# A change to a kernel

A Trainium2 kernel in raw Bass. Each change is traced through the code before it is run; then its result is given, and at the end why.

## The inputs

From the reference program:

~~~python
D_MODEL = 1024
BATCH = 1
SEQ = 512
DEPTH = 1
CHUNK = 128
N_SGU_GROUPS = 8
SGU_WIDTH = D_MODEL
SGU_GROUP_DIM = SGU_WIDTH // N_SGU_GROUPS
N_HEADS = 8
HEAD_DIM = 128
ATTN_WIDTH = N_HEADS * HEAD_DIM
Q_BLOCK = 128
D_FF = -(-8 * D_MODEL // (3 * 256)) * 256
EPS = 1e-6
_IN_SIZES = (SGU_WIDTH, SGU_WIDTH, ATTN_WIDTH, ATTN_WIDTH, ATTN_WIDTH, D_MODEL, D_MODEL, N_HEADS)
IN_WIDTH = sum(_IN_SIZES)
IN_SPLITS = tuple(int(s) for s in np.cumsum(_IN_SIZES)[:-1])
SC_WIDTH = D_MODEL // 4
SC_GROUPS = 4
SC_KERNEL = 3
SB_HEAD_DIM = 64
SB_HEADS = (D_MODEL // 4) // SB_HEAD_DIM
SB_WIDTH = SB_HEADS * SB_HEAD_DIM
SB_BLOCK = 128
SSM_INNER = D_MODEL // 2
SSM_HEAD_DIM = 64
SSM_HEADS = SSM_INNER // SSM_HEAD_DIM
SSM_GROUPS = 2
SSM_STATE = 64
SSM_CONV = 4
SSM_CHUNK = 256
SSM_CONV_DIM = SSM_INNER + 2 * SSM_GROUPS * SSM_STATE
N_BRANCH = 3
FFN_HIDDEN = -(-8 * D_MODEL // (3 * 256)) * 256
NORM_EPS = 1e-6
N_MOD = 6
IN_PROJ = sum(PROJ_SIZES)
def setup_inputs(seed=0):
    out = dict(first_inputs(seed))
    for name, value in second_inputs(seed + 1).items():
        if name != "x":
            out[name + "_2"] = value
    return out
def setup_inputs(seed=0):
    import zlib
    import numpy as np
    out = dict(_drawn_inputs(seed))
    spreads = {}
    factors = {'g_post_mix_2': 3.342,
     'g_pre_ffn_2': 2.841,
     'g_post_ffn_2': 3.59,
     'ssm_conv_b_2': 8.0,
     'ssm_a_log_2': 4.113,
     'ssm_d_2': 7.059,
     'ssm_norm_w_2': 8.0}
    for name, (base, spread) in spreads.items():
        noise = np.random.default_rng([zlib.crc32(name.encode()), seed]).standard_normal(out[name].shape)
        drawn = base * np.exp(spread * noise) if base else spread * noise
        out[name] = __import__('jax').numpy.asarray(drawn.astype(out[name].dtype))
    for name, factor in factors.items():
        out[name] = (out[name] * factor).astype(out[name].dtype)
    return out
~~~

## The kernel

This version passes the check below. Parts that the changes do not touch are left out, as marked.

~~~python
from contextlib import ExitStack
import numpy as np
import concourse.bass as bass
from concourse import mybir
F32 = mybir.dt.float32
F32R = mybir.dt.float32r
ALU = mybir.AluOpType
ACT = mybir.ActivationFunctionType
AX_X = mybir.AxisListType.X
P = 128
TOK = 512
NT = TOK // P
D = 1024
KD = D // P
FF = 2816
KF = FF // P
HEADS = 8
EPS = 1e-6
MASKED = -1e30
KB = 1024
U_COL, VS_COL, Q_COL, K_COL, VA_COL, GA_COL, GB_COL, F_COL = (D * n for n in range(8))
SC_COL, SBQ_COL, SBV_COL, Z_COL, XBC_COL, DT_COL, GATE_COL = 0, 768, 1280, 1536, 2048, 2816, 2824
SB_HEADS = 4
SSM_HD = 64
CONV_K, SHORT_K = 4, 3
PAD = CONV_K
STREAM = [
# ... lines 28 to 56 left out
UNITS, FIRST = lay_out_stream()
class Pace:
    def __init__(self, turn=None, units=0, rounds=0, mids=0, raw=(0, 0)):
        self.turn, self.units, self.rounds, self.mids, self.raw = turn, units, rounds, mids, raw
    def by(self, per_turn):
        return 0 if self.turn is None else self.turn * per_turn
STILL = Pace()
def pair_pace(turn):
    return Pace(turn, units=2, rounds=1, raw=(32, 32))
def chunk_pace(turn):
    return Pace(turn, units=2, rounds=1, mids=1, raw=(32, 32))
def down_pace(turn):
    return Pace(turn, units=6, rounds=1, mids=5, raw=(96, 96))
def merge_pace(turn):
    slot_of_branch = (FIRST["merge"] + 3) % 2
    return Pace(turn, units=4, rounds=2, raw=(80, 64) if slot_of_branch == 0 else (64, 80))
def build(nc, a, out):
    with ExitStack() as ctx:
        base = 16512
        def at(name, kb, shape, dt=F32):
            return nc.alloc_sbuf_tensor_at(name, shape, dt, offset=base + int(kb * KB))
        def sem(name):
            return ctx.enter_context(nc.semaphore(name))
# ... lines 80 to 82 left out
        h_hi = at("h_hi", 48, [P, KD, TOK], F32R)
        h_lo = at("h_lo", 64, [P, KD, TOK], F32R)
# ... lines 85 to 88 left out
        A = 96
# ... lines 90 to 137 left out
        M = 184
# ... lines 139 to 152 left out
        row_b = at("row_b", M + 18.5, [HEADS, TOK])
        silu_t = at("silu_t", M + 16.5, [P, 2, TOK])
        S0 = M + 20.5
        places = [S0]
        def small(name, n, dt=F32, parts=P):
            t = at(name, places[0], [parts, n], dt)
            places[0] += (n * 4 + 31) // 32 * 32 / KB
            return t
        wf = small("wf", 64)
        wf_hi = small("wf_hi", 64, F32R)
        wf_lo = small("wf_lo", 64, F32R)
        wf2 = small("wf2", 64)
        wf2_hi = small("wf2_hi", 64, F32R)
        wf2_lo = small("wf2_lo", 64, F32R)
        gain_1 = small("gain_1", KD)
        gain_2 = small("gain_2", KD)
        gain_3 = small("gain_3", KD)
        gain_4 = small("gain_4", KD)
        sgu_g = small("sgu_g", KD)
        bias_f = small("bias_f", 1)
        bias_dt = small("bias_dt", 1)
        a_log = small("a_log", 1)
        a_neg = small("a_neg", 1)
# ... lines 176 to 199 left out
        bank = ctx.enter_context(nc.psum_tensor("bank", [P, 8, 512], F32))
        def sems(*names):
            return [sem(n) for n in names]
# ... lines 203 to 207 left out
        consts, small_in, gain_1_in, x_again, wf_split = sems("consts", "small_in", "gain_1_in", "x_again", "wf_split")
# ... lines 209 to 216 left out
        row_mm, row_lin, row_ln, row_ready, rows_turned, cols_ready = sems(
            "row_mm", "row_lin", "row_ln", "row_ready", "rows_turned", "cols_ready")
# ... lines 219 to 234 left out
        def wait(eng, s, value):
            if not isinstance(value, int) or value > 0:
                eng.wait_ge(s, value)
        def wait_used(eng, n, pace=STILL):
            if n < 0:
                assert pace is STILL
                return
            kind, value = UNITS[n]["used"]
            if kind == "full":
                wait(eng, acc_full, value + pace.by(4 * pace.rounds))
            else:
                wait(eng, mid_used, value + pace.by(pace.mids))
        def wait_full(eng, n, b, pace=STILL):
            wait(eng, acc_full, UNITS[n]["full"] + b + 1 + pace.by(4 * pace.rounds))
        def wait_emptied(eng, n, b, pace=STILL):
            u = UNITS[n]
            wait(eng, emptied[2 * u["half"] + b], u["round"] + 1 + pace.by(pace.rounds))
        def ktiles(t, k, width):
            return t[:, :].rearrange("p (k c) -> p k c", c=width)[:, 0:k, :]
        class Chain:
            def __init__(self, eng, s):
                self.eng, self.sem, self.count, self.turn, self.each = eng, s, 0, None, 0
            def then(self, ins):
                self.count += 1
                ins.then_inc(self.sem, 1)
                self.wait()
            def wait(self):
                v = self.count if self.turn is None else self.count + self.turn * self.each
                self.eng.wait_ge(self.sem, v)
            def enter(self, turn, each):
                self.turn, self.each, self.first = turn, each, self.count
            def leave(self, turns):
                assert self.count - self.first == self.each
                self.count, self.turn = self.first + turns * self.each, None
# ... lines 269 to 272 left out
        WIDTH = [TOK - P * j for j in range(NT)]
        START = [sum(WIDTH[:j]) for j in range(NT)]
        ATT_TASKS = [(h, i) for h in range(HEADS) for i in range(NT)]
        SB_TASKS = [(h, j) for h in range(SB_HEADS) for j in reversed(range(NT))]
        SSD_TASKS = [(h, j) for h in range(HEADS) for j in range(NT)]
        SB_QUARTERS = [range(5 * s // 4, 5 * (s + 1) // 4) for s in range(len(SB_TASKS))]
        MOD_PAIRS = [(0, 1), (2, 3), (6, 7), (8, 9), (4, 5), (10, 11)]
        DVE_STEPS = ["m0 x0 m1 x1 m2 m3 n0 x2 n1 x3 n2 n3", "m0 x0 m1 x1 m2 x2 m3 x3 n0 n1 n2 n3",
                     "m0 x0 m1 x1 m2 n0 x2 m3 n1 x3 n2 n3", "m0 x0 m1 x1 m2 x2 m3 x3"]
        ACT_STEPS = ["q0 q1 s0 q2 n0 s1 q3 n1 s2 s3 n2 n3", "q0 q1 s0 q2 s1 q3 s2 n0 n1 s3 n2 n3",
                     "q0 q1 s0 q2 n0 s1 q3 n1 s2 s3 n2 n3", "q0 q1 q2 q3"]
        POOL_STEPS = ["p0 p1 r0 p2 r1 p3 r2 r3", "p0 p1 r0 p2 r1 p3 r2 r3", "p0 p1 r0 p2 r1 p3 r2 r3", "p0 p1 p2 p3"]
        def steps(order):
            return [(step[0], int(step[1])) for step in order.split()]
        HALVES = [slice(0, 512), slice(512, 1024)]
        POST_UNIT = [n_out + 3, n_dn + 11, n_out2 + 3, n_dn2 + 11]
        SMALL = 24
        block = ctx.enter_context(nc.Block())
        @block.sync
        def _(sp):
            def kview(name):
                return a[name][0].rearrange("(k p) n -> p k n", p=P)
            w_in, w_in2 = kview("w_in"), kview("w_in_2")
            def free(n, pace=STILL):
                wait(sp, lo_done, n - 1 + pace.by(pace.units))
            def load(n, dst, src):
                sp.dma_start(dst, src).then_inc(raw_in[UNITS[n]["slot"]], 16)
            def load_f(n, w, col, pace=STILL):
                free(n, pace)
                r = ktiles(raw[UNITS[n]["slot"]], 8, 256)
                for k in (0, 4):
                    load(n, r[:, k:k + 4, :], w[:, k:k + 4, bass.ds(col, 256)])
            def load_t(n, w, k0, col, pace):
                free(n, pace)
                kt = UNITS[n]["kt"]
                r = ktiles(raw[UNITS[n]["slot"]], kt, 512)
                for k in (0, kt // 2):
                    load(n, r[:, k:k + kt // 2, :], w[:, k0 + k:k0 + k + kt // 2, bass.ds(col, 512)])
            def stream_f(n0, w, col0, turns):
                with sp.Fori(0, turns) as i:
                    for j in range(2):
                        load_f(n0 + j, w, 512 * i + (col0 + 256 * j), pair_pace(i))
            def stream_t(n0, w, col0):
                with sp.Fori(0, 2) as c:
                    for j in range(2):
                        load_t(n0 + j, w, 4 * j, 512 * c + col0, chunk_pace(c))
            def stream_up(n0, wg, wu, up_col):
                with sp.Fori(0, KF // 2) as i:
                    for j in range(2):
                        free(n0 + j, pair_pace(i))
                        r = ktiles(raw[UNITS[n0 + j]["slot"]], 8, 256)
                        load(n0 + j, r[:, :, 0:P], wg[:, :, bass.ds(256 * i + P * j, P)])
                        load(n0 + j, r[:, :, P:2 * P], wu[:, :, bass.ds(256 * i + (up_col + P * j), P)])
            def stream_down(n0, w):
                with sp.Fori(0, 2) as c:
                    for j in range(6):
                        load_t(n0 + j, w, UNITS[n0 + j]["k0"], 512 * c, down_pace(c))
            def column(name):
                return a[name][0].rearrange("(k p) -> p k", p=P)
# ... lines 332 to 357 left out
            def next_gain(name, k):
                wait_emptied(sp, POST_UNIT[k - 1], 3)
                sp.dma_start(gain_row[:], a[name][0].partition_broadcast(P)).then_inc(gain_in, 16)
# ... lines 361 to 412 left out
        def _(gp):
            chain = Chain(gp, pool_chain)
            then = chain.then
            for t, keep, fill, step, mult, op in (
                    (ident_r, 1.0, 0.0, -1, 1, ALU.is_equal),
                    (mask_qk, 0.0, MASKED, -1, 1, ALU.is_ge),
                    (mask_st, 0.0, MASKED, 1, -1, ALU.is_ge),
                    (mask_strict, 0.0, MASKED, 1, -1, ALU.is_gt),
                    (one_st, 1.0, 0.0, 1, -1, ALU.is_ge),
                    (one_strict, 1.0, 0.0, 1, -1, ALU.is_gt),
                    (neg_suffix, -1.0, 0.0, -1, 1, ALU.is_ge)):
                then(gp.memset(mod_acc[:, 0, 0:P], keep))
                then(gp.affine_select(out=t[:], in_=mod_acc[:, 0, 0:P], compare_op=op, fill=fill, base=0,
                                      pattern=[[step, P]], channel_multiplier=mult))
            then(gp.tensor_tensor(head_sel[:], ident[:, 0:HEADS], ident[:, 32:32 + HEADS], ALU.add))
            then(gp.memset(ones[:], 1.0))
            then(gp.tensor_scalar(neg_ones[:], ones[:], -1.0, None, ALU.mult))
            then(gp.tensor_scalar(zeros_st[:], ones[:, 0:1], 0.0, None, ALU.mult))
            gp.memset(power[:], -0.5).then_inc(consts, 1)
            gp.wait_ge(consts, 1)
            def root(sq, t, ready):
                total = sq[:, t:t + 1]
                then(gp.tensor_scalar(total, total, sq[:, NT + t:NT + t + 1], EPS, ALU.add, ALU.add))
                gp.tensor_tensor(inv_rms[:, t:t + 1], total, power[:], ALU.pow).then_inc(ready, 1)
            def post_norm(k):
                for what, t in steps(POOL_STEPS[k]):
                    if what == "p":
                        gp.wait_ge(y_squared, 8 * k + NT + t + 1)
                        root(sq_y, t, y_root)
                    else:
                        gp.wait_ge(x_squared, 8 * (k + 1) + 2 * t + 2)
                        root(sq_x, t, x_root)
# ... lines 445 to 514 left out
        def _(act):
            then = Chain(act, act_chain).then
            def split(n, pace=STILL, part=None):
                if n >= len(UNITS):
                    return
                u = UNITS[n]
                s, size = u["slot"], 512 * u["kt"]
                wait(act, raw_in[s], u["raw"] + pace.by(pace.raw[s]))
                wait_used(act, n - 2, pace)
                cols = slice(0, size) if part is None else slice(size // 2 * part, size // 2 * (part + 1))
                ins = act.copy(w_hi[s][:, cols], raw[s][:, cols])
                if part != 0:
                    ins.then_inc(hi_done, 1)
            def square(dst, src, where):
                return act.activation(dst, src, ACT.Square, scale=float(D) ** -0.5, accum_out=where)
            def norm_rows(c, x, xn, t):
                act.wait_ge(x_root, NT * c + t + 1)
                act.activation(xn[:, t, 0:512], x[:, t, 0:512], ACT.Copy, scale=inv_rms[:, t:t + 1]).then_inc(xn_a_ready, 1)
            def hi_parts(c, gain, shift):
                if shift is not None:
                    act.wait_ge(mod_out, 2 * c - 2)
                for k in range(KD):
                    act.wait_ge(tr_ready, KD * c + k + 1)
                    g = gain[:, k:k + 1]
                    if shift is None:
                        ins = act.activation(h_hi[:, k, :], bank[:, 4 + k % 4, :], ACT.Copy, scale=g)
                    elif k % 2 == 0:
                        ins = act.activation(h_hi[:, k, :], bank[:, 4 + k % 4, :], ACT.Identity, bias=shift[:, k:k + 1], scale=g)
                    else:
                        if k > 1:
                            act.wait_ge(h_lo_done, KD * c + k - 1)
                        then(act.activation(h_tmp[:, 1, :], bank[:, 4 + k % 4, :], ACT.Identity, bias=shift[:, k:k + 1], scale=g))
                        ins = act.copy(h_hi[:, k, :], h_tmp[:, 1, :])
                    ins.then_inc(h_hi_done, 1)
            def post_norm(k, n0, units, y, xn, gain, shift):
                def square_bank(c, t):
                    wait_full(act, n0 + units * c + units - 1, t)
                    square(y[:, t, HALVES[c]], bank[:, t, :], sq_y[:, NT * c + t:NT * c + t + 1]).then_inc(y_squared, 1)
# ... lines 553 to 571 left out
            def take(n, b, dst, pace=STILL, func=ACT.Copy, scale=1.0):
                wait_full(act, n, b, pace)
                act.activation(dst, bank[:, 2 * UNITS[n]["half"] + b, :], func, scale=scale).then_inc(
                    emptied[2 * UNITS[n]["half"] + b], 1)
            def chunks(n0, y, func=ACT.Copy):
                with act.Fori(0, 2) as c:
                    pace = chunk_pace(c)
                    for j in range(2):
                        split(n0 + j + 1, pace)
                    for t in range(NT):
                        take(n0 + 1, t, y[:, t, bass.ds(512 * c, 512)], pace, func)
            def hidden(n0, which):
                act.preload_act_table(ACT.Silu)
                with act.Fori(0, KF // 2) as i:
                    pace = pair_pace(i)
                    for j in range(2):
                        n = n0 + j
                        split(n + 1, pace)
                        take(n, 0, silu_t[:, j, :], pace, ACT.Silu)
                        wait_emptied(act, n, 1, pace)
                        act.copy(act_hi[:, bass.ds(2 * i + j, 1), :].rearrange("p a n -> p (a n)"),
                                 bank[:, 4 + j, :]).then_inc(act_hi_done, 1)
            def softplus_tail():
                rb = row_b[0:HEADS, :]
                then(act.activation(rb, row_a[0:HEADS, :], ACT.Abs))
                then(act.activation(rb, rb, ACT.Exp, scale=-1.0))
                act.activation(rb, rb, ACT.Ln, bias=1.0).then_inc(row_ln, 1)
# ... lines 599 to 601 left out
                for half, cols in enumerate(HALVES):
                    square(xn_1[:, t, cols], x_in[:, t, cols], sq_x[:, NT * half + t:NT * half + t + 1]).then_inc(x_squared, 1)
                if t > 0:
                    norm_rows(0, x_in, xn_1, t - 1)
            norm_rows(0, x_in, xn_1, NT - 1)
            act.wait_ge(gain_1_in, 16)
            hi_parts(0, gain_1, None)
            split(n_q + 1)
            act.wait_ge(small_in, 16 * SMALL)
            act.copy(wf_hi[:], wf[:]).then_inc(wf_split, 1)
            act.copy(wf2_hi[:], wf2[:]).then_inc(wf_split, 1)
            act.activation(c_silu[:], c_col[:], ACT.Silu).then_inc(c_ready, 1)
            act.preload_act_table_set("natural_log_exp_and_others")
            then(act.activation(a_neg[0:HEADS, :], a_log[0:HEADS, :], ACT.Exp))
            for j in range(4):
                if j > 0:
                    split(n_q + j + 1)
                take(n_q + j, 0, q_t[:, 2 * j, :], STILL, ACT.Copy, float(P) ** -0.5)
            with act.Fori(0, 2) as i:
                pace = pair_pace(i)
                for j in range(2):
                    split(n_k + j + 1, pace)
                    dst = k_t[:, bass.ds(4 * i + 2 * j, 1), :]
                    take(n_k + j, 0, dst.rearrange("p a n -> p (a n)"), pace)
            act.wait_ge(row_lin, 1)
            softplus_tail()
            chunks(n_va, v_att)
            for s, (h, i) in enumerate(ATT_TASKS):
                n, w = n_g + h, P * (i + 1)
                act.wait_ge(max_ready, s + 1)
                wait(act, pt_ready, s - 1)
                act.activation(prob[:, s % 2, 0:w], bank[:, 4 + s % 2, 0:w], ACT.Exp, bias=neg_max[:, s % 2:s % 2 + 1],
                               accum_out=row_sum[:, s % 2:s % 2 + 1]).then_inc(prob_ready, 1)
                if i == 0:
                    if h > 0:
                        take(n - 1, 1, gates[:, 2 * h - 1, :], STILL, ACT.Tanh, 0.5)
# ... lines 638 to 661 left out
            for t in range(0, NT, 2):
                wait_full(act, n_v2, t)
                act.copy(v2[:, t, :], bank[:, t, 0:256]).then_inc(emptied[t], 1)
            act.preload_act_table_set("natural_log_exp_and_others")
            act.wait_ge(row_lin, 2)
            softplus_tail()
            split(n_x + 1)
# ... lines 669 to 692 left out
            for hp in range(2):
                act.wait_ge(av_done, 8 * (hp + 1))
                act.copy(sb_hi[:, hp, :], bank[:, 6 + hp, :]).then_inc(sb_hi_done, 1)
            act.preload_act_table(ACT.Silu)
            for c in range(6):
# ... lines 698 to 704 left out
            for s in range(8):
                g, j = divmod(s, NT)
                act.wait_ge(cb_ready, s + 1)
                act.copy(cb[:, g, START[j]:START[j] + WIDTH[j]], bank[:, 4 + s % 4, 0:WIDTH[j]]).then_inc(cb_done, 1)
            for s, (h, j) in enumerate(SSD_TASKS):
                w = WIDTH[j]
# ... lines 711 to 722 left out
            def gate_pair(n, g, pace):
                for f in range(2):
                    take(n, f, sig[:, 2 * g + f, :], pace, ACT.Sigmoid)
            def merged_hi_parts(pair, p, pace):
                for f in range(2):
                    act.wait_ge(m2_ready, 2 * pair + f + 1 + pace.by(2))
                    act.copy(m2_hi[:, bass.ds(2 * p + (2 * pair + f), 1), :].rearrange("p a n -> p (a n)"),
                             m2_tmp[:, f, :]).then_inc(m2_hi_done, 1)
            split(n_mg + 1)
            gate_pair(n_mg, 0, STILL)
            for c in range(2):
                act.wait_ge(short_done, c + 1)
                act.copy(sc_hi[:, c, :], sc_raw[:, 4 + c, PAD:PAD + TOK]).then_inc(sc_hi_done, 1)
            split(n_mg + 2)
            gate_pair(n_mg + 1, 1, STILL)
            split(n_mg + 3)
            for c in range(4):
                act.wait_ge(y_normed, c + 1)
                act.copy(ssm_hi[:, c, :], y_ssm[:, c, :]).then_inc(ssm_hi_done, 1)
            gate_pair(n_mg + 2, 2, STILL)
            split(n_mg + 4)
# ... lines 744 to 755 left out
        def _(dve):
            chain = Chain(dve, dve_chain)
            then = chain.then
            def split(n, pace=STILL, part=None):
                if n >= len(UNITS):
                    return
                u = UNITS[n]
                s, size = u["slot"], 512 * u["kt"]
                wait(dve, hi_done, n + 1 + pace.by(pace.units))
                cols = slice(0, size) if part is None else slice(size // 2 * part, size // 2 * (part + 1))
                ins = dve.tensor_tensor(w_lo[s][:, cols], raw[s][:, cols], w_hi[s][:, cols].bitcast(F32), ALU.subtract)
                if part != 0:
                    ins.then_inc(lo_done, 1)
            def take(n, b, dst, pace=STILL):
                wait_full(dve, n, b, pace)
                dve.tensor_copy(dst, bank[:, 2 * UNITS[n]["half"] + b, :]).then_inc(emptied[2 * UNITS[n]["half"] + b], 1)
            def norm_rows(c, x, xn, t):
                dve.wait_ge(x_root, NT * c + t + 1)
                dve.tensor_scalar(xn[:, t, 512:], x[:, t, 512:], inv_rms[:, t:t + 1], None, ALU.mult).then_inc(xn_b_ready, 1)
            def lo_parts(c, gain, shift):
                if shift is not None:
                    dve.wait_ge(mod_out, 2 * c - 2)
                for k in range(KD):
                    src = bank[:, 4 + k % 4, :]
                    dve.wait_ge(h_hi_done, KD * c + k + 1)
                    if shift is None:
                        dve.scalar_tensor_tensor(h_lo[:, k, :], src, gain[:, k:k + 1], h_hi[:, k, :].bitcast(F32),
                                                 ALU.mult, ALU.subtract).then_inc(h_lo_done, 1)
                    else:
                        if k % 2 == 0:
                            wait(dve, h_lo_done, KD * c + k - 1)
                            then(dve.tensor_scalar(h_tmp[:, 0, :], src, gain[:, k:k + 1], shift[:, k:k + 1], ALU.mult, ALU.add))
                        dve.tensor_tensor(h_lo[:, k, :], h_tmp[:, k % 2, :], h_hi[:, k, :].bitcast(F32),
                                          ALU.subtract).then_inc(h_lo_done, 1)
            def post_norm(k, n0, units, y, old, xn, gain, shift):
                def gain_bank(c, t):
                    dve.wait_ge(y_squared, 8 * k + NT * c + t + 1)
                    dve.tensor_tensor(y[:, t, HALVES[c]], bank[:, t, :], gain_row[:, HALVES[c]], ALU.mult).then_inc(emptied[t], 1)
# ... lines 794 to 803 left out
                for what, t in steps(DVE_STEPS[k]):
                    if what == "m":
                        gain_bank(1, t)
                    elif what == "x":
# ... lines 808 to 814 left out
                        for cols in HALVES:
                            dve.scalar_tensor_tensor(x_res[:, t, cols], y[:, t, cols], inv_rms[:, t:t + 1], old[:, t, cols],
                                                     ALU.mult, ALU.add).then_inc(x_added, 1)
                    else:
                        if k == 1:
# ... lines 820 to 823 left out
            def chunks(n0, y):
                with dve.Fori(0, 2) as c:
                    pace = chunk_pace(c)
                    for j in range(2):
                        split(n0 + j + 1, pace)
                    if y is not None:
                        for t in range(NT):
                            wait_emptied(dve, n0 + 1, t, pace)
                            ins = dve.bn_stats(bn6[:, bass.ds(6 * c + 12 * t, 6)], y[:, t, bass.ds(512 * c, 512)])
                        ins.then_inc(stats_done, 1)
            def hidden(n0, which):
                with dve.Fori(0, KF // 2) as i:
                    pace = pair_pace(i)
                    for j in range(2):
# ... lines 838 to 846 left out
                        dve.tensor_tensor(act_lo[:, m, :].rearrange("p a n -> p (a n)"), bank[:, 4 + j, :],
                                          act_hi[:, m, :].bitcast(F32).rearrange("p a n -> p (a n)"),
                                          ALU.subtract).then_inc(act_lo_done, 1)
            def mod_columns(pair, dst, scale):
                dve.wait_ge(mod_read, pair + 1)
                if scale:
                    ins = dve.scalar_tensor_tensor(dst[:], bank[:, 7, 0:KD], 1.0, dst[:], ALU.add, ALU.mult)
                else:
                    ins = dve.tensor_copy(dst[:], bank[:, 7, 0:KD])
                ins.then_inc(mod_out, 1)
            def mod_gate(pair, k, b):
                dve.wait_ge(gain_in, 16 * k)
                dve.wait_ge(mod_read, pair + 1)
                dve.tensor_tensor(gain_row[:, 0:512], gain_row[:, 0:512], bank[:, b, :], ALU.mult)
                dve.tensor_tensor(gain_row[:, 512:1024], gain_row[:, 512:1024], bank[:, b + 1, :], ALU.mult).then_inc(mod_out, 1)
            def split_rows(src, dst):
                then(dve.tensor_scalar(dst[:], h_hi[:, 0, :].bitcast(F32), 0.0, None, ALU.mult))
                then(dve.tensor_copy(dst[0:HEADS, :], src))
                dve.tensor_tensor(dst[32:32 + HEADS, :], src, dst[0:HEADS, :].bitcast(F32), ALU.subtract).then_inc(rows_split, 1)
            split(0)
            for t in range(NT):
                norm_rows(0, x_in, xn_1, t)
            dve.wait_ge(gain_1_in, 16)
            lo_parts(0, gain_1, None)
            dve.wait_ge(small_in, 16 * SMALL)
            dve.wait_ge(wf_split, 2)
            dve.tensor_tensor(wf_lo[:], wf[:], wf_hi[:].bitcast(F32), ALU.subtract)
            dve.tensor_tensor(wf2_lo[:], wf2[:], wf2_hi[:].bitcast(F32), ALU.subtract).then_inc(wf_split, 1)
            for n0, dst in ((n_q, q_t), (n_k, k_t)):
                with dve.Fori(0, 2) as i:
                    pace = pair_pace(i)
                    for j in range(2):
                        split(n0 + j + 1, pace)
                        d = dst[:, bass.ds(4 * i + (2 * j + 1), 1), :].rearrange("p a n -> p (a n)")
                        if n0 == n_q:
                            wait_full(dve, n0 + j, 1, pace)
                            b = 2 * UNITS[n0 + j]["half"] + 1
                            dve.tensor_scalar(d, bank[:, b, :], float(P) ** -0.5, None, ALU.mult).then_inc(emptied[b], 1)
                        else:
                            take(n0 + j, 1, d, pace)
            ra, rb = row_a[0:HEADS, :], row_b[0:HEADS, :]
            dve.wait_ge(row_mm, 1)
            dve.tensor_scalar(ra, bank[0:HEADS, 4, :], bias_f[0:HEADS, :], None, ALU.add).then_inc(row_lin, 1)
            dve.wait_ge(row_ln, 1)
            then(dve.scalar_tensor_tensor(ra, ra, 0.0, rb, ALU.min, ALU.subtract))
            then(dve.tensor_tensor_scan(rb, ra, ra, 0.0, ALU.add, ALU.bypass))
            then(dve.tensor_scalar(ra, rb, -1.0, None, ALU.mult))
            split_rows(ra, c_rows)
            chunks(n_va, None)
            for s in range(len(ATT_TASKS) + 3):
                if s >= 3 and ATT_TASKS[s - 3][1] == NT - 1:
                    dve.wait_ge(pv_done, s - 2)
                    dve.tensor_copy(q_t[:, ATT_TASKS[s - 3][0], :], bank[:, 7, :]).then_inc(head_out, 1)
                if s < len(ATT_TASKS):
                    h, i = ATT_TASKS[s]
                    w, b = P * (i + 1), s % 2
                    dve.wait_ge(score_ready, s + 1)
                    dve.tensor_reduce(neg_max[:, b:b + 1], bank[:, 4 + b, 0:w], AX_X, ALU.max, negate=True).then_inc(max_ready, 1)
# ... lines 905 to 924 left out
            for t in range(NT):
                dve.wait_ge(ln_root, t + 1)
                dve.tensor_scalar(v_sgu[:, t, :], v_sgu[:, t, :], mean_var[:, 2 * t:2 * t + 1], inv_rms[:, t:t + 1],
                                  ALU.subtract, ALU.mult).then_inc(v_normed, 1)
            dve.wait_ge(gated_b, KD)
            for f in range(KD):
# ... lines 931 to 940 left out
                then(dve.scalar_tensor_tensor(m, gates[:, f, :], 1.0, m, ALU.add, ALU.mult))
                dve.tensor_tensor(m, m, q_t[:, f, :], ALU.add).then_inc(merged, 1)
                dve.wait_ge(merged_hi, f + 1)
                dve.scalar_tensor_tensor(mrg_lo[:, f, :], m, 0.5, mrg_hi[:, f, :].bitcast(F32), ALU.mult,
                                         ALU.subtract).then_inc(merged_lo, 1)
            post_norm(0, n_out, 2, y_out, x_in, xn_2, gain_2, None)
            hidden(n_up, 0)
# ... lines 948 to 955 left out
                else:
                    take(n_qk2 + j, 1, qk2[:, 3, :])
            split(n_v2 + 1)
            for t in range(1, NT, 2):
                wait_full(dve, n_v2, t)
                dve.tensor_copy(v2[:, t, :], bank[:, t, 0:256]).then_inc(emptied[t], 1)
            mod_columns(2, shift_col[1], False)
            dve.memset(xbc_raw[:, :, 0:PAD], 0.0).then_inc(pads_zero, 1)
            dve.wait_ge(row_mm, 2)
            dve.tensor_scalar(ra, bank[0:HEADS, 4, :], bias_dt[0:HEADS, :], None, ALU.add).then_inc(row_lin, 1)
            dve.wait_ge(row_ln, 2)
            then(dve.scalar_tensor_tensor(ra, ra, 0.0, rb, ALU.max, ALU.add))
            then(dve.tensor_scalar(rb, ra, a_neg[0:HEADS, :], -1.0, ALU.mult, ALU.mult))
            dve.tensor_tensor_scan(rb, rb, rb, 0.0, ALU.add, ALU.bypass).then_inc(row_ready, 1)
            split(n_x + 1)
            dve.wait_ge(pads_zero, 1)
            def convolve(c, k):
                o = PAD - (CONV_K - 1) + k
                x, w, out_c = xbc_raw[:, c, o:o + TOK], conv_w[:, 6 * k + c:6 * k + c + 1], xs_t[:, c, :]
                if k == CONV_K - 1:
                    wait_emptied(dve, n_x + c // 2, 0)
                    then(dve.tensor_scalar(out_c, x, w, conv_b[:, c:c + 1], ALU.mult, ALU.add))
                elif k > 0:
                    then(dve.scalar_tensor_tensor(out_c, x, w, out_c, ALU.mult, ALU.add))
                else:
                    dve.scalar_tensor_tensor(out_c, x, w, out_c, ALU.mult, ALU.add).then_inc(conv_even, 1)
            for s in range(len(SB_TASKS) + 2):
                if s < len(SB_TASKS):
# ... lines 984 to 990 left out
                    then(dve.tensor_copy(sp_hi[:, j_cols], sp))
                    dve.tensor_tensor(sp_lo[:, j_cols], sp, sp_hi[:, j_cols].bitcast(F32), ALU.subtract).then_inc(sp_ready, 1)
                if 3 <= s < 15:
                    convolve(2 * ((s - 3) // CONV_K), CONV_K - 1 - (s - 3) % CONV_K)
# ... lines 995 to 1002 left out
            for hp in range(2):
                dve.wait_ge(sb_hi_done, hp + 1)
                dve.tensor_tensor(sb_lo[:, hp, :], bank[:, 6 + hp, :], sb_hi[:, hp, :].bitcast(F32), ALU.subtract).then_inc(sb_lo_done, 1)
            dve.wait_ge(rows_turned, 1)
            dve.tensor_copy(dt_col[:], bank[:, 5, 0:NT * HEADS])
# ... lines 1008 to 1019 left out
            def gate_z(c):
                dve.wait_ge(z_silu, c + 1)
                dve.wait_ge(y_pair, c + 1)
                dve.tensor_tensor(y_ssm[:, c, :], y_ssm[:, c, :], z_t[:, c, :], ALU.mult).then_inc(y_gated, 1)
            for s, (h, j) in enumerate(SSD_TASKS):
# ... lines 1025 to 1037 left out
                if s % 8 == 2 and s > 8:
                    finish_pair = (s - 8) // 8
                    dve.wait_ge(ys_done, 8 * (finish_pair + 1))
                    dve.scalar_tensor_tensor(y_ssm[:, finish_pair, :], xs_t[:, finish_pair, :], d_col[:, finish_pair:finish_pair + 1],
                                             bank[:, 6 + finish_pair % 2, :], ALU.mult, ALU.add).then_inc(y_pair, 1)
                    gate_z(finish_pair)
            dve.wait_ge(ys_done, len(SSD_TASKS))
            dve.scalar_tensor_tensor(y_ssm[:, 3, :], xs_t[:, 3, :], d_col[:, 3:4], bank[:, 7, :], ALU.mult, ALU.add).then_inc(y_pair, 1)
            gate_z(3)
            take(n_sc + 2, 1, sc_raw[:, 5, PAD:PAD + TOK])
# ... lines 1048 to 1061 left out
            for c in range(2):
                dve.wait_ge(sc_hi_done, c + 1)
                dve.tensor_tensor(sc_lo[:, c, :], sc_raw[:, 4 + c, PAD:PAD + TOK], sc_hi[:, c, :].bitcast(F32), ALU.subtract).then_inc(sc_lo_done, 1)
            dve.wait_ge(ss_ready, 1)
            dve.tensor_scalar(ms_ssm[:], bank[:, 4, 0:2 * NT], 1.0 / 256, EPS, ALU.mult, ALU.add).then_inc(ms2_ready, 1)
            split(n_mg + 2)
            dve.wait_ge(rr_ready, 1)
# ... lines 1069 to 1077 left out
            for c in range(4):
                dve.wait_ge(ssm_hi_done, c + 1)
                dve.tensor_tensor(ssm_lo[:, c, :], y_ssm[:, c, :], ssm_hi[:, c, :].bitcast(F32), ALU.subtract).then_inc(ssm_lo_done, 1)
            def merge(n, pair, p, pace):
                for g in range(3):
                    for f in range(2):
                        wait_emptied(dve, n + g, f, pace)
                for f in range(2):
# ... lines 1086 to 1092 left out
                    wait_emptied(dve, n + 3, f, pace)
                    dve.tensor_tensor(m, m, ga, ALU.add).then_inc(m2_ready, 1)
                for f in range(2):
                    dve.wait_ge(m2_hi_done, 2 * pair + f + 1 + pace.by(2))
                    t = bass.ds(2 * p + (2 * pair + f), 1)
                    dve.tensor_tensor(m2_lo[:, t, :].rearrange("p a n -> p (a n)"), m2_tmp[:, f, :],
                                      m2_hi[:, t, :].bitcast(F32).rearrange("p a n -> p (a n)"), ALU.subtract).then_inc(m2_lo_done, 1)
            split(n_mg + 4)
            merge(n_mg, 0, 0, STILL)
# ... lines 1102 to 1112 left out
        def _(pe):
            def three_passes(o, st_hi, st_lo, mv_hi, mv_lo, first, last):
                pe.matmul(o, st_hi, mv_hi, start=first, stop=False)
                pe.matmul(o, st_hi, mv_lo, start=False, stop=False)
                return pe.matmul(o, st_lo, mv_hi, start=False, stop=last)
            def feature_part(n, f, k):
                u = UNITS[n]
                hi, lo = ktiles(w_hi[u["slot"]], 8, 256), ktiles(w_lo[u["slot"]], 8, 256)
                fs = slice(P * f, P * f + P)
                ins = three_passes(bank[:, 2 * u["half"] + f, :], hi[:, k, fs], lo[:, k, fs], h_hi[:, k, :], h_lo[:, k, :],
                                   k == 0, k == KD - 1)
                if k == KD - 1:
                    ins.then_inc(acc_full, 1)
            def feature_tile(n, f, pace=STILL, ks=range(KD)):
                u = UNITS[n]
                if ks[0] == 0:
                    wait(pe, lo_done, n + 1 + pace.by(pace.units))
                    wait(pe, emptied[2 * u["half"] + f], u["round"] + pace.by(pace.rounds))
                for k in ks:
                    feature_part(n, f, k)
            def quarter(n, q):
                feature_tile(n, q // 2, ks=range(4 * (q % 2), 4 * (q % 2) + 4))
            def f_pairs(n0, turns, c=None, xn=None):
                if c is not None:
                    first_tile(c, xn, n0)
                    feature_tile(n0, 1)
                    for f in range(2):
                        feature_tile(n0 + 1, f)
                    n0, turns = n0 + 2, turns - 1
                with pe.Fori(0, turns) as i:
                    for j in range(2):
                        for f in range(2):
                            feature_tile(n0 + j, f, pair_pace(i))
            def token_unit(n, x_hi, x_lo, k0, first, last, pace, width=512):
                u = UNITS[n]
                kt = 8 if width == 256 else u["kt"]
                hi, lo = ktiles(w_hi[u["slot"]], kt, width), ktiles(w_lo[u["slot"]], kt, width)
                wait(pe, lo_done, n + 1 + pace.by(pace.units))
                for t in range(NT):
                    ts = slice(P * t, P * t + P)
                    if first:
                        wait(pe, emptied[t], u["round"] + pace.by(pace.rounds))
                    for k in range(kt):
                        ins = three_passes(bank[:, t, 0:width], x_hi[:, k0 + k, ts], x_lo[:, k0 + k, ts],
                                           hi[:, k, :], lo[:, k, :], first and k == 0, last and k == kt - 1)
                    if last:
                        ins.then_inc(acc_full, 1)
                if not last:
                    ins.then_inc(mid_used, 1)
            def chunks(n0, x_hi, x_lo, there=None):
                with pe.Fori(0, 2) as c:
                    for j in range(2):
                        if there is not None:
                            pe.wait_ge(there, 4 * j + 4)
                        token_unit(n0 + j, x_hi, x_lo, 4 * j, j == 0, j == 1, chunk_pace(c))
            def down(n0, which):
                with pe.Fori(0, 2) as c:
                    for j in range(6):
                        u = UNITS[n0 + j]
                        pe.wait_ge(act_lo_done, KF * which + u["k0"] + u["kt"])
                        token_unit(n0 + j, act_hi, act_lo, u["k0"], j == 0, j == 5, down_pace(c))
            def turn_ktile(xn, k):
                for t in range(NT):
                    ins = pe.transpose(bank[:, 4 + k % 4, P * t:P * t + P], xn[:, t, P * k:P * k + P], ident[:])
                ins.then_inc(tr_ready, 1)
# ... lines 1178 to 1183 left out
                            ins.then_inc(tr_ready, 1)
                wait(pe, lo_done, n + 1)
                wait(pe, emptied[2 * UNITS[n]["half"]], UNITS[n]["round"])
                pe.wait_ge(xn_b_ready, NT * c + NT)
                for k in range(KD):
                    pe.wait_ge(h_lo_done, KD * c + k + 1)
                    feature_part(n, 0, k)
                    if k < 4:
                        turn_ktile(xn, k + 4)
            def narrow(hi, lo):
                for k in range(KD):
                    ks = slice(8 * k, 8 * k + 8)
                    ins = three_passes(bank[0:HEADS, 4, :], hi[:, ks], lo[:, ks], h_hi[:, k, :], h_lo[:, k, :],
                                       k == 0, k == KD - 1)
                ins.then_inc(row_mm, 1)
            def mod_columns(pair):
                pe.wait_ge(mod_summed, 2 * pair + 2)
                for q in range(KD):
                    ins = pe.matmul(bank[:, 7, q:q + 1], mod_acc[:, q // 4, P * (q % 4):P * (q % 4) + P], ones[:, 0:1],
                                    start=True, stop=True)
                ins.then_inc(mod_read, 1)
            def mod_gate(pair, b):
                pe.wait_ge(mod_summed, 2 * pair + 2)
                for w in range(2):
                    ins = pe.matmul(bank[:, b + w, :], ones[:], mod_acc[:, w, :], start=True, stop=True)
                ins.then_inc(mod_read, 1)
            def head_row(h):
                return head_sel[:, h:h + 1].to_broadcast([P, P])
            pe.wait_ge(consts, 1)
            f_pairs(n_q, 2, c=0, xn=xn_1)
            f_pairs(n_k, 2)
            pe.wait_ge(wf_split, 3)
            narrow(wf_hi, wf_lo)
            chunks(n_va, h_hi, h_lo)
            for f in range(2):
                for n in (n_q + 2, n_q + 3, n_k + 2, n_k + 3):
                    wait_emptied(pe, n, f)
            for t in range(NT):
                wait_emptied(pe, n_va + 3, t)
            pe.wait_ge(rows_split, 1)
            for s in range(len(ATT_TASKS) + 2):
                if s < len(ATT_TASKS):
                    h, i = ATT_TASKS[s]
                    w, b = P * (i + 1), 4 + s % 2
                    wait(pe, prob_ready, s - 1)
                    pe.matmul(bank[:, b, 0:w], head_row(h), c_rows[:, 0:w], start=True, stop=False)
                    pe.matmul(bank[:, b, P * i:w], ident_r[:], mask_qk[:], start=False, stop=False)
                    pe.matmul(bank[:, b, 0:w], q_t[:, h, P * i:P * i + P], k_t[:, h, 0:w],
                              start=False, stop=True).then_inc(score_ready, 1)
                    quarter(n_g + h, i)
                if 1 <= s <= len(ATT_TASKS):
# ... lines 1235 to 1267 left out
                        ins.then_inc(sgu_ready, 1)
            chunks(n_out, mrg_hi, mrg_lo, there=merged_lo)
            f_pairs(n_up, KF // 2, c=1, xn=xn_2)
            mod_columns(1)
            down(n_dn, 0)
            first_tile(2, xn_1, n_qk2)
            feature_tile(n_qk2, 1)
            for f in range(2):
                feature_tile(n_qk2 + 1, f)
            narrow(wf2_hi, wf2_lo)
            token_unit(n_v2, h_hi, h_lo, 0, True, True, STILL, 256)
            mod_columns(2)
            pe.wait_ge(row_lin, 2)
            for f in range(2):
                wait_emptied(pe, n_qk2, f)
                wait_emptied(pe, n_qk2 + 1, f)
            for t in range(NT):
                wait_emptied(pe, n_v2, t)
            def eighth(r):
                feature_tile(n_x + r // 8, (r // 4) % 2, ks=range(2 * (r % 4), 2 * (r % 4) + 2))
            for s in range(len(SB_TASKS) + 2):
                if s < len(SB_TASKS):
                    h, j = SB_TASKS[s]
                    rows, w = slice(SSM_HD * (h % 2), SSM_HD * (h % 2) + SSM_HD), WIDTH[j]
                    wait(pe, att_ready, s - 1)
                    pe.matmul(bank[:, 4 + s % 2, 0:w], qk2[rows, 2 + h // 2, P * j:P * j + P], qk2[rows, h // 2, P * j:TOK],
# ... lines 1294 to 1310 left out
                if s >= 2:
# ... lines 1312 to 1316 left out
                    pe.matmul(bank[rows, 6 + h // 2, P * j:TOK], v2[:, j, SSM_HD * h:SSM_HD * h + SSM_HD], att[:, s % 2, 0:WIDTH[j]],
                              start=False, stop=(j == 0)).then_inc(av_done, 1)
                if s < len(SB_TASKS):
                    for r in range(5 * s // 2 + 2, 5 * (s + 1) // 2):
# ... lines 1321 to 1347 left out
            for s in range(len(SSD_TASKS) + 2):
                if s < len(SSD_TASKS):
# ... lines 1350 to 1354 left out
                    pe.matmul(bank[:, b, 0:P], head_row(h), a_rows[:, P * j:P * j + P], start=True, stop=False)
                    pe.matmul(bank[:, b, 0:P], ident_r[:], mask_st[:], start=False, stop=True).then_inc(dec_ready, 1)
                    if s % 2 == 0:
                        r = s // 2
# ... lines 1359 to 1367 left out
            def gate_unit(n, pace):
                for f in range(2):
                    feature_tile(n, f, pace)
            def branches(n, pace):
                u = UNITS[n]
                hi, lo = ktiles(w_hi[u["slot"]], 8, 256), ktiles(w_lo[u["slot"]], 8, 256)
                wait(pe, lo_done, n + 1 + pace.by(pace.units))
                for f in range(2):
                    fs = slice(P * f, P * f + P)
                    wait(pe, emptied[2 + f], u["round"] + pace.by(pace.rounds))
                    for b, k0, x_hi, x_lo, kt in ((4 + 2 * f, 2, sb_hi, sb_lo, 2), (5 + 2 * f, 4, ssm_hi, ssm_lo, 4), (2 + f, 0, sc_hi, sc_lo, 2)):
                        for k in range(kt):
                            ins = three_passes(bank[:, b, :], hi[:, k0 + k, fs], lo[:, k0 + k, fs], x_hi[:, k, :], x_lo[:, k, :],
                                               k == 0, k == kt - 1)
                    ins.then_inc(acc_full, 1)
# ... lines 1383 to 1418 left out
INPUTS = [
# ... lines 1420 to 1425 left out
def kernel(**inputs):
# ... lines 1427 to 1430 left out
    for name in INPUTS:
        array = np.ascontiguousarray(inputs[name])
        arrays[f"in_{name}"] = array
        args[name] = nc.dram_tensor(f"in_{name}", array.shape, mybir.dt.from_np(array.dtype), kind="ExternalInput").ap()
    out = nc.dram_tensor("out_0", arrays["in_x"].shape, F32, kind="ExternalOutput").ap()
# ... lines 1436 to 1439 left out
~~~

## The check

Each version is built for the chip and then run in the instruction-level simulator with its race detector on. The run must end, and the outputs must be finite and agree with the reference within bounds. A version can fail by a data race, a semaphore race, a deadlock, NaN or inf, wrong values, a read of memory that it has not written, or a refusal by the build. The simulator fills memory that was never written with NaN and refuses most reads of bytes that still belong to an earlier tile. The race detector takes semaphore waits and drains, with what follows from them, as order. Queue order serves between TensorE's matmuls and transposes, except in the row-tile case below; on another engine it does not order a compute instruction's write after an earlier compute instruction's read, whatever the distance. It also counts as data races, when nothing orders them, two engines on one PSUM bank and 32-partition quadrant, reads included; two matmuls from different row tiles of one tiling mode into one bank and quadrant; and two Pool instructions in which different Q7 cores both read or both write the same 16 partitions, the cores being counted from each operand's start partition. A wait on an engine's compute instruction covers its earlier compute instructions. Most reads of SBUF or PSUM bytes last written under another tensor's name are refused, padding included.

## Change 1, to the kernel above

~~~diff
--- before.py
+++ after.py
@@ -159,11 +159,8 @@
             places[0] += (n * 4 + 31) // 32 * 32 / KB
             return t
         wf = small("wf", 64)
-        wf_hi = small("wf_hi", 64, F32R)
-        wf_lo = small("wf_lo", 64, F32R)
+        wf_both = small("wf_both", 40 * KD, F32R)
         wf2 = small("wf2", 64)
-        wf2_hi = small("wf2_hi", 64, F32R)
-        wf2_lo = small("wf2_lo", 64, F32R)
         gain_1 = small("gain_1", KD)
         gain_2 = small("gain_2", KD)
         gain_3 = small("gain_3", KD)
@@ -287,6 +284,8 @@
         HALVES = [slice(0, 512), slice(512, 1024)]
         POST_UNIT = [n_out + 3, n_dn + 11, n_out2 + 3, n_dn2 + 11]
         SMALL = 24
+        wf_hi, wf_lo = ktiles(wf_both, KD, 40)[:, :, 0:8], ktiles(wf_both, KD, 40)[:, :, 32:40]
+        wf_raw, wf2_raw = ktiles(wf, KD, 8), ktiles(wf2, KD, 8)
         block = ctx.enter_context(nc.Block())
         @block.sync
         def _(sp):
@@ -425,6 +424,7 @@
                 then(gp.affine_select(out=t[:], in_=mod_acc[:, 0, 0:P], compare_op=op, fill=fill, base=0,
                                       pattern=[[step, P]], channel_multiplier=mult))
             then(gp.tensor_tensor(head_sel[:], ident[:, 0:HEADS], ident[:, 32:32 + HEADS], ALU.add))
+            gp.memset(wf_both[:].bitcast(F32), 0.0)
             then(gp.memset(ones[:], 1.0))
             then(gp.tensor_scalar(neg_ones[:], ones[:], -1.0, None, ALU.mult))
             then(gp.tensor_scalar(zeros_st[:], ones[:, 0:1], 0.0, None, ALU.mult))
@@ -608,8 +608,8 @@
             hi_parts(0, gain_1, None)
             split(n_q + 1)
             act.wait_ge(small_in, 16 * SMALL)
-            act.copy(wf_hi[:], wf[:]).then_inc(wf_split, 1)
-            act.copy(wf2_hi[:], wf2[:]).then_inc(wf_split, 1)
+            act.wait_ge(consts, 1)
+            act.copy(wf_hi, wf_raw).then_inc(wf_split, 1)
             act.activation(c_silu[:], c_col[:], ACT.Silu).then_inc(c_ready, 1)
             act.preload_act_table_set("natural_log_exp_and_others")
             then(act.activation(a_neg[0:HEADS, :], a_log[0:HEADS, :], ACT.Exp))
@@ -625,6 +625,7 @@
                     take(n_k + j, 0, dst.rearrange("p a n -> p (a n)"), pace)
             act.wait_ge(row_lin, 1)
             softplus_tail()
+            act.copy(wf_hi, wf2_raw).then_inc(wf_split, 1)
             chunks(n_va, v_att)
             for s, (h, i) in enumerate(ATT_TASKS):
                 n, w = n_g + h, P * (i + 1)
@@ -869,9 +870,8 @@
             dve.wait_ge(gain_1_in, 16)
             lo_parts(0, gain_1, None)
             dve.wait_ge(small_in, 16 * SMALL)
-            dve.wait_ge(wf_split, 2)
-            dve.tensor_tensor(wf_lo[:], wf[:], wf_hi[:].bitcast(F32), ALU.subtract)
-            dve.tensor_tensor(wf2_lo[:], wf2[:], wf2_hi[:].bitcast(F32), ALU.subtract).then_inc(wf_split, 1)
+            dve.wait_ge(wf_split, 1)
+            dve.tensor_tensor(wf_lo, wf_raw, wf_hi.bitcast(F32), ALU.subtract).then_inc(wf_split, 1)
             for n0, dst in ((n_q, q_t), (n_k, k_t)):
                 with dve.Fori(0, 2) as i:
                     pace = pair_pace(i)
@@ -886,12 +886,15 @@
                             take(n0 + j, 1, d, pace)
             ra, rb = row_a[0:HEADS, :], row_b[0:HEADS, :]
             dve.wait_ge(row_mm, 1)
-            dve.tensor_scalar(ra, bank[0:HEADS, 4, :], bias_f[0:HEADS, :], None, ALU.add).then_inc(row_lin, 1)
+            then(dve.tensor_scalar(ra, bank[0:HEADS, 4, :], bias_f[0:HEADS, :], None, ALU.add))
+            dve.tensor_tensor(ra, ra, bank[32:32 + HEADS, 4, :], ALU.add).then_inc(row_lin, 1)
             dve.wait_ge(row_ln, 1)
             then(dve.scalar_tensor_tensor(ra, ra, 0.0, rb, ALU.min, ALU.subtract))
             then(dve.tensor_tensor_scan(rb, ra, ra, 0.0, ALU.add, ALU.bypass))
             then(dve.tensor_scalar(ra, rb, -1.0, None, ALU.mult))
             split_rows(ra, c_rows)
+            dve.wait_ge(wf_split, 3)
+            dve.tensor_tensor(wf_lo, wf2_raw, wf_hi.bitcast(F32), ALU.subtract).then_inc(wf_split, 1)
             chunks(n_va, None)
             for s in range(len(ATT_TASKS) + 3):
                 if s >= 3 and ATT_TASKS[s - 3][1] == NT - 1:
@@ -962,7 +965,8 @@
             mod_columns(2, shift_col[1], False)
             dve.memset(xbc_raw[:, :, 0:PAD], 0.0).then_inc(pads_zero, 1)
             dve.wait_ge(row_mm, 2)
-            dve.tensor_scalar(ra, bank[0:HEADS, 4, :], bias_dt[0:HEADS, :], None, ALU.add).then_inc(row_lin, 1)
+            then(dve.tensor_scalar(ra, bank[0:HEADS, 4, :], bias_dt[0:HEADS, :], None, ALU.add))
+            dve.tensor_tensor(ra, ra, bank[32:32 + HEADS, 4, :], ALU.add).then_inc(row_lin, 1)
             dve.wait_ge(row_ln, 2)
             then(dve.scalar_tensor_tensor(ra, ra, 0.0, rb, ALU.max, ALU.add))
             then(dve.tensor_scalar(rb, ra, a_neg[0:HEADS, :], -1.0, ALU.mult, ALU.mult))
@@ -1190,11 +1194,11 @@
                     feature_part(n, 0, k)
                     if k < 4:
                         turn_ktile(xn, k + 4)
-            def narrow(hi, lo):
+            def narrow():
+                both = ktiles(wf_both, KD, 40)
                 for k in range(KD):
-                    ks = slice(8 * k, 8 * k + 8)
-                    ins = three_passes(bank[0:HEADS, 4, :], hi[:, ks], lo[:, ks], h_hi[:, k, :], h_lo[:, k, :],
-                                       k == 0, k == KD - 1)
+                    pe.matmul(bank[0:40, 4, :], both[:, k, :], h_hi[:, k, :], start=k == 0, stop=False)
+                    ins = pe.matmul(bank[0:40, 4, :], both[:, k, :], h_lo[:, k, :], start=False, stop=k == KD - 1)
                 ins.then_inc(row_mm, 1)
             def mod_columns(pair):
                 pe.wait_ge(mod_summed, 2 * pair + 2)
@@ -1212,8 +1216,8 @@
             pe.wait_ge(consts, 1)
             f_pairs(n_q, 2, c=0, xn=xn_1)
             f_pairs(n_k, 2)
-            pe.wait_ge(wf_split, 3)
-            narrow(wf_hi, wf_lo)
+            pe.wait_ge(wf_split, 2)
+            narrow()
             chunks(n_va, h_hi, h_lo)
             for f in range(2):
                 for n in (n_q + 2, n_q + 3, n_k + 2, n_k + 3):
@@ -1274,7 +1278,8 @@
             feature_tile(n_qk2, 1)
             for f in range(2):
                 feature_tile(n_qk2 + 1, f)
-            narrow(wf2_hi, wf2_lo)
+            pe.wait_ge(wf_split, 4)
+            narrow()
             token_unit(n_v2, h_hi, h_lo, 0, True, True, STILL, 256)
             mod_columns(2)
             pe.wait_ge(row_lin, 2)
~~~

### Trace

1. The hunks in order.
 - Small buffers: four 64-column F32R tensors go; `wf_both` (320 columns, F32R) comes.
 - Views: `wf_hi` = columns 0:8 and `wf_lo` = columns 32:40 of each 40-wide k-tile; `wf_raw`, `wf2_raw` are `[P, 8, 8]` views.
 - Pool: `gp.memset(wf_both[:].bitcast(F32), 0.0)` before the `ones` memset.
 - ACT: waits `consts`, copies `wf_raw`; a second copy of `wf2_raw` follows `softplus_tail()`.
 - DVE: the first `wf_lo` after `wf_split` 1; the row sum in two instructions, twice; the second `wf_lo` after `wf_split` 3.
 - PE: `narrow()` writes `bank[0:40, 4, :]` with two matmuls per k; waits on `wf_split` 2 and 4.

2. Space. The start is 16512 + 204.5·1024 = 225920 bytes; 224 KiB is 229376, so 3456 bytes lie above it. The old six weight buffers took 6·256 = 1536 bytes; the new three take 256 + 1280 + 256 = 1792, a growth of 256. The five gains take 160 bytes and the four one-column tensors 128, so 2080 are used and about 1,350 remain for the left-out small tensors. Their total cannot be formed. This stays open as a small risk.

3. Views. `ktiles(wf_both, KD, 40)` splits 320 columns into 8 tiles of 40. Slices 0:8 and 32:40 do not overlap. `wf_raw` splits 64 columns into 8 by 8, the same k order as the old `8 * k` slices. Shapes match in each copy and subtract: `[128, 8, 8]`.

4. Does the result keep its value? For k = 0, `both[:, 0, :]` is stationary with 40 columns, so partitions 0..7 receive hi·h_hi + hi·h_lo, and partitions 32..39 receive lo·h_hi + lo·h_lo. Columns 8..31 are zeros. k = 3 accumulates with `start=False`; k = 7 ends with `stop` on its second matmul. The DVE adds both row groups and the bias. This equals the three passes plus a tiny lo·lo term. `start=k == 0` clears the bits in both quadrants the output touches, since the Trainium skill (PSUM) gives the zero region as the bank times every quadrant written. The values hold.

5. Is bank 4, now with quadrant 1, free at each `narrow`? Before the first, `hi_parts` and `lo_parts` read bank 4 for k = 0 and 4; PE waited `h_lo_done` through all KD in `first_tile`, and those waits cover all 128 partitions. Afterwards PE next writes bank 4 in attention, after `pe.wait_ge(rows_split, 1)`, which DVE raises after both bank reads. At the second, `first_tile(2, ...)` has the same waits; afterwards `token_unit` uses banks 0..3, `mod_columns` uses bank 7, and `pe.wait_ge(row_lin, 2)` stands before the next score matmuls. No engine meets another in the bank.

6. The new row sum. `then(dve.tensor_scalar(ra, ...))` waits for its own completion, then `tensor_tensor(ra, ra, bank[32:40, 4, :])` adds and raises `row_lin`. It has one PSUM input, legal for VectorE. The SBUF input starts at partition 0 and the PSUM one at 32; the refusal described by the Trainium skill (VectorE) compares SBUF inputs only, so the pair is not caught. `row_lin` still rises once per use, 1 then 2, and ACT's read in `softplus_tail` follows the final write.

7. `wf_split` by hand. ACT's first copy makes 1. DVE waits 1, writes `wf_lo`, makes 2. PE waits 2, runs `narrow`, raises `row_mm` to 1. DVE waits it and raises `row_lin`; ACT waits it, runs `softplus_tail`, copies `wf2_raw` and makes 3. DVE waits `row_ln` 1, runs its scan, waits 3, makes 4. PE waits 4 before the second `narrow`. No increment can stand in for another, because 3 lies behind PE's wait on 2 through `row_mm`. ACT does not wait on DVE between `row_ln` and the copy, so no cycle forms; `chunks(n_va)` starts after that on both engines.

8. Overwrites. ACT's second write of `wf_hi` must follow PE's reads and DVE's read in the first subtract. PE's are done at `row_mm` 1, and DVE's subtract completed before PE passed `wf_split` 2. `row_lin` carries both. DVE's second `wf_lo` write follows its own wait on `row_mm`. Zero columns 8..31 are never overwritten, so the second use finds them intact.

9. The memset's order. It carries no increment, but `gp.memset(power[:], -0.5).then_inc(consts, 1)` comes later on Pool and a wait on a compute instruction covers earlier compute ones. ACT waits `consts` before its copy, DVE is behind ACT through `wf_split`, and PE waits `consts` at its start. Every byte of the 40 columns is written under `wf_both` before the first read.

10. Is the memset a legal source for an F32R matmul? `both` is read by `pe.matmul` as F32R, while columns 8..31 come only from an instruction whose output is typed F32 through `bitcast`. Every visible producer of another F32R matmul operand writes with an F32R output: `act.copy(w_hi...)`, the `tensor_tensor` into `w_lo`, `affine_select` into `ident_r` and the masks. Bitcasts to F32 otherwise appear on operands being read. Two places avoid a plain zero fill: `zeros_st` is `ones * 0.0`, and `split_rows` zeroes its destination with `tensor_scalar(dst[:], h_hi[:, 0, :].bitcast(F32), 0.0, None, ALU.mult)`, which costs a 512-wide pass where a memset would do. That shape fits a builder that wants each producer of an F32R matmul operand to round to F32R. Zero itself is exact, so only a dtype check could object; the Trainium skill does not say whether one exists. The suspicion stays open and is the most serious one.

11. Weighing. Ordering, semaphores, PSUM quadrants and arithmetic all close. Two matters remain, and both would surface at the build: the F32-typed memset feeding an F32R matmul, and the 256 extra bytes. The first has indirect but repeated support in the code. If the build accepts it, the riskiest new access is ACT's rewrite of `wf_hi`, closed by `act.wait_ge(row_lin, 1)`. The forecast leans to a refusal by the build, with a clean pass as the close alternative.

Verdict before the run: the build refuses it (chance of passing: 39 in 100).

### Result

The version passed the check. It also gave the right result on a Trainium2 chip.

## Why change 1 passed

A near version deadlocked:

~~~text
DeadlockException: Deadlock detected!
simulate(): machine quiescent with 47 timeline(s) still parked — deadlock:
  core 0 I-1760: parked on SemWait { wait: SyncWait { sync_type: semaphore, id: 113, ant_name: Some("consts"), wait_mode: sem_ge_imm, wait_value: Some(2), wait_reg: None }, receive_overhead_ns: 8 }
  core 0 I-200: parked on SemWait { wait: SyncWait { sync_type: semaphore, id: 103, ant_name: Some("lo_done"), wait_mode: sem_ge_imm, wait_value: Some(2), wait_reg: None }, receive_overhead_ns: 0 }
[cut]
~~~

From that version to this one:

~~~diff
--- before.py
+++ after.py
@@ -609,5 +609,5 @@
             split(n_q + 1)
             act.wait_ge(small_in, 16 * SMALL)
-            act.wait_ge(consts, 2)
+            act.wait_ge(consts, 1)
             act.copy(wf_hi, wf_raw).then_inc(wf_split, 1)
             act.activation(c_silu[:], c_col[:], ACT.Silu).then_inc(c_ready, 1)
~~~

`gp.memset(wf_both[:].bitcast(F32), 0.0)` raises no semaphore, yet ACT on another engine then overwrites part of those bytes. `act.wait_ge(consts, 1)` is a cover. The increment it waits for is on the later Pool instruction `gp.memset(power[:], -0.5).then_inc(consts, 1)`, and by the check's text a wait on an engine's compute instruction covers its earlier compute ones. DVE follows ACT through `wf_split`, and PE has its own `pe.wait_ge(consts, 1)`.

The value must not exceed what the code raises. The printed code raises `consts` once, and the added memset does not count. The near version asked for 2, and its message shows I-1760 parked on `consts` with `wait_value: Some(2)`. ACT therefore never made `act.copy(wf_hi, wf_raw)`. DVE stayed at `dve.wait_ge(wf_split, 1)`, before the `split` calls that raise `lo_done` past the 1 from `split(0)`. I-200, parked on `lo_done` 2, is likely SP's `free` or PE's `feature_tile`, held by that.

The rewrite of the shared buffer also holds. ACT's second copy follows `row_lin`, which stands behind `row_mm` and so behind PE's reads. The new F32R operand was accepted by the build and gave the right result on the chip.

The trace in hindsight. Step 10 went wrong. It read a builder rule out of coding style: "That shape fits a builder that wants each producer of an F32R matmul operand to round to F32R". No printed line states such a rule; still it set the forecast. The printed code gave only indirect hints, a `tensor_scalar` fill in `split_rows` and F32R outputs elsewhere. The result shows that this F32 zero fill is accepted; it tells nothing about nonzero F32 data.

Step 2 recounts correctly: 3456 bytes, 256 of growth, about 1,350 left before the unseen small tensors. The build shows that they fit.

Steps 4 to 9 stand. Step 9 already closed the order of the memset through the single `consts` increment, the wait that the near version got wrong. Step 11 then ranked an unsupported suspicion above the closed steps.

To carry over. When an initialising write without its own increment is put before an existing signalled compute instruction on the same engine, check that each consumer waits for that signal or follows, through another semaphore, an engine that did, and that the wait value includes its increment and does not exceed the increments actually made. Do not turn a coding habit about dtypes into a builder refusal without a stated rule.
